# A change to a kernel

A Trainium2 kernel in raw Bass. Each change is traced through the code before it is run; then its result is given, and at the end why.

## The inputs

From the reference program:

~~~python
D_MODEL = 1024
BATCH = 1
SEQ = 256
DEPTH = 2
DEC_BATCH = 8
DEC_SEQ = 8
PAST_LEN = 1024
PAGE_SIZE = 128
N_EVEN = (DEPTH + 1) // 2
N_ODD = DEPTH // 2
HEAD_DIM = 64
BLK = 128
RMS_EPS = 1e-6
NEG = -1e30
A_Q_HEADS = D_MODEL // 128
A_KV_HEADS = A_Q_HEADS // 4
A_GQA = A_Q_HEADS // A_KV_HEADS
A_WINDOW = 128
A_Q_W = A_Q_HEADS * HEAD_DIM
A_KV_W = A_KV_HEADS * HEAD_DIM
B_WIDTH = D_MODEL // 2
B_GROUP_CH = 16
B_GROUPS = B_WIDTH // B_GROUP_CH
B_STATE = 64
C_WIDTH = D_MODEL // 2
C_BLOCKS = 8
C_BLOCK_W = C_WIDTH // C_BLOCKS
C_CONV = 4
C_POWER = 8.0
D_PAIRS = ((128, 1), (512, 4), (2048, 16))
D_N_GROUPS = 3
D_HEADS_PER = 4
D_QKV_W = D_N_GROUPS * D_HEADS_PER * HEAD_DIM
D_OUT_W = D_HEADS_PER * HEAD_DIM
T5_BUCKETS = 32
T5_MAX_DIST = 2048
T5_HEADS = A_Q_HEADS + D_N_GROUPS * D_HEADS_PER
MOE_GROUPS = 4
MOE_PER_GROUP = 4
MOE_EXPERTS = MOE_GROUPS * MOE_PER_GROUP
MOE_TOPK = 2
MOE_FF = 256
EVEN_IN = A_Q_W + 2 * A_KV_W + B_WIDTH
EVEN_OUT = A_Q_W + B_WIDTH
~~~

The reference program's inputs, by name, type and shape:

~~~text
x_prompt: float32 [1, 256, 1024]
x_sample: float32 [8, 8, 1024]
cache_a_kv: float32 [1, 8, 128, 2, 2, 64]
state_b: float32 [1, 8, 32, 64, 2]
state_c_h: float32 [1, 8, 512]
state_c_conv: float32 [1, 8, 3, 512]
cache_d_g0: float32 [1, 8, 128, 2, 4, 64]
cache_d_g1: float32 [1, 8, 512, 2, 4, 64]
cache_d_g2: float32 [1, 8, 1024, 2, 4, 64]
rel_table: float32 [32, 20]
norm_mix: float32 [2, 1024]
norm_ffn: float32 [2, 1024]
norm_final: float32 [1024]
w_in_even: float32 [1, 1024, 1280]
w_out_even: float32 [1, 1024, 1024]
sinks_a: float32 [1, 8]
s5_a_re: float32 [1, 32, 64]
s5_a_im: float32 [1, 32, 64]
s5_log_dt: float32 [1, 32]
s5_b_re: float32 [1, 32, 64, 16]
s5_b_im: float32 [1, 32, 64, 16]
s5_c_re: float32 [1, 32, 16, 64]
s5_c_im: float32 [1, 32, 16, 64]
s5_d: float32 [1, 512]
s5_glu_w: float32 [1, 512, 512]
s5_glu_b: float32 [1, 512]
w_in_odd: float32 [1, 1024, 3328]
w_out_odd: float32 [1, 768, 1024]
conv_w: float32 [1, 4, 512]
conv_b: float32 [1, 512]
gate_a_w: float32 [1, 8, 64, 64]
gate_a_b: float32 [1, 512]
gate_x_w: float32 [1, 8, 64, 64]
gate_x_b: float32 [1, 512]
lru_lambda: float32 [1, 512]
moe_router_g: float32 [2, 1024, 4]
moe_router_g_b: float32 [2, 4]
moe_router_e: float32 [2, 1024, 16]
moe_router_e_b: float32 [2, 16]
moe_w_gate: float32 [2, 16, 1024, 256]
moe_w_up: float32 [2, 16, 1024, 256]
moe_w_down: float32 [2, 16, 256, 1024]
~~~

## The kernel

This version passes the check below. Parts that the changes do not touch are left out, as marked.

~~~python
import math
from contextlib import ExitStack
import numpy as np
import concourse.bass as bass
from concourse import mybir
F32 = mybir.dt.float32
I32 = mybir.dt.int32
U32 = mybir.dt.uint32
BF16 = mybir.dt.bfloat16
ALU = mybir.AluOpType
ACT = mybir.ActivationFunctionType
AX = mybir.AxisListType
P = 128
D = 1024
KC = D // P
SEQ, NB, NS = 256, 8, 8
TOK = SEQ + NB * NS
ROWS = (P, P, NB * NS)
# ... lines 19 to 22 left out
G, GC, NST, CH = 32, 16, 64, 8
NCH = TOK // CH
PCH = SEQ // CH
PAIRS = G // 2
NBUCK = 32
A_H, D_H = 8, 4
WIN = ((128, 1), (512, 4), (2048, 16))
CACHE = (128, 512, 1024)
# ... lines 31 to 37 stand in the diff
    if n < exact:
        return n
    v = np.log(np.float32(n) / np.float32(exact)).astype(np.float32) / np.float32(math.log(2048 / exact)) * np.float32(exact)
    return min(exact + int(np.float32(v)), NBUCK - 1)
def bias_of(table, heads, dist, far, dil):
    ok = (0 <= dist) & (dist <= far) & (dist % dil == 0)
# ... lines 44 to 46 left out
class Carve:
    def __init__(self, tensor, size, at=0):
        self.tensor, self.size, self.at = tensor, size, at
    def take(self, *shape):
        n = int(np.prod(shape))
        assert self.at + n <= self.size, (self.at, n, self.size)
        ap = self.tensor[:, self.at:self.at + n]
        self.at += n
        names = "abcdef"[:len(shape)]
        if len(shape) > 1:
            ap = ap.rearrange("p (" + " ".join(names) + ") -> p " + " ".join(names),
                              **{c: s for c, s in zip(names[1:], shape[1:])})
        return ap
class Link:
    def __init__(self, eng, sem):
        self.eng, self.sem, self.n = eng, sem, 0
    def __call__(self, ins):
        self.n += 1
        ins.then_inc(self.sem, 1)
        self.eng.wait_ge(self.sem, self.n)
class Core:
    def __init__(self, nc, ctx):
        self.nc, self.ctx = nc, ctx
        sb = lambda name, shape, dt=F32: ctx.enter_context(nc.sbuf_tensor(name, shape, dt))
        self.ring = sb("ring", [P, RING * SLOT])
        self.resid = sb("resid", [P, 3, D])
        self.xnT = sb("xnT", [P, KC, TOK])
        self.ident = sb("ident", [P, P])
        self.small = sb("small", [P, 40 + 4 * KC])
        self.cols = self.small[:, 0:40]
        self.gains = self.small[:, 40:].rearrange("p (l k) -> p l k", l=4)
        self.stat = sb("stat", [P, 16])
        self.AR = 28900
# ... lines 80 to 97 stand in the diff
    def keep_sem(self, name):
        return self.nc.alloc_semaphore(name)
    def recycle(self):
# ... lines 101 to 110 left out
    def keep_clock_up(self, bank, n):
        for _ in range(n):
            self.nc.tensor.matmul(bank[:, :], self.ident[:, :], self.resid[:, 0, 0:512], start=True, stop=True)
    def slot(self, i, n=SLOT):
        at = self.items[i][0]
        if at < RING:
            return self.ring[:, at * SLOT:at * SLOT + n]
        end = self.AR - (SLOTS - 1 - at) * SLOT
# ... lines 119 to 132 stand in the diff
COL_D, COL_GLU_B, COL_CONV_W, COL_CONV_B, COL_GA_B, COL_GX_B, COL_LAM = 0, 4, 8, 24, 28, 32, 36
def norm_steps(c, block, name, gain, xn):
    nc = c.nc
    sq_ok, ms_ok, rstd_ok = c.sem(name + "_sq"), c.sem(name + "_ms"), c.sem(name + "_rstd")
    xn_ok, pe_t, own, turned = c.sem(name + "_xn"), c.sem(name + "_pe_t"), c.sem(name + "_own"), c.sem(name + "_turned")
    @block.scalar
    def _(act):
        for t, rows in enumerate(ROWS):
            nc.scalar.activation(xn[0:rows, t], c.resid[0:rows, t], ACT.Square,
# ... lines 142 to 145 left out
    def _(dve):
        v, link = nc.vector, Link(dve, own)
# ... lines 148 to 151 left out
        for t, rows in enumerate(ROWS):
            v.tensor_scalar(xn[0:rows, t], c.resid[0:rows, t], c.stat[0:rows, 6 + t:7 + t], None,
                            ALU.mult).then_inc(xn_ok, 1)
        for t, rows in enumerate(ROWS):
# ... lines 156 to 162 left out
    def _(pe):
        for t, rows in enumerate(ROWS):
# ... lines 165 to 182 left out
def even_arena(c):
    t = {}
    ar = Carve(c.arena, c.AR)
    t["qT"], t["qS"], t["kT"], t["v"] = ar.take(4, SEQ), ar.take(NB, 32), ar.take(TOK), ar.take(3, P)
    t["uT"] = ar.take(4, TOK)
    late = ar.take(640)
# ... lines 189 to 205 left out
    at = ar.at
# ... lines 207 to 209 left out
    ar = Carve(c.arena, t_end(at), at)
# ... lines 211 to 227 left out
    zero = Carve(c.ring, SLOT, 4 * D)
# ... lines 229 to 232 left out
def copy_cache(eng, dst, src, w, row, copies):
# ... lines 234 to 237 left out
    eng.dma_start(dst[:, n * row:(w - NS) * row], old[:, (NS + n) * row:w * row]).then_inc(copies, 16)
def copy_d_cache(eng, x, n, copies):
    copy_cache(eng, x[f"o_d{n}_old"], x[f"cache_d_g{n}"], CACHE[n], 2 * D_H * HD, copies)
def even_mixer_block(c, x, ev, copies, zeroed):
# ... lines 242 to 264 left out
    yT, ygT, xn, bbar, bbd, oS, vs = (ev[n] for n in ("yT", "ygT", "xn", "bbar", "bbd", "oS", "vs"))
# ... lines 266 to 268 left out
    late = ev["late"]
# ... lines 270 to 276 left out
    bank = lambda name: c.bank[BANK_JOBS.index(name) % 8]
# ... lines 278 to 281 left out
    def filled(eng, name):
        eng.wait_ge(full, BANK_JOBS.index(name) + 1)
    def emptied(eng, name):
        if name in ACT_JOBS:
            eng.wait_ge(a_empty, ACT_JOBS.index(name) + 1)
        else:
            eng.wait_ge(d_empty, DVE_JOBS.index(name) + 1)
    group = lambda j, par: 2 * j + par
    with nc.Block(no_gpsimd_drain=True) as block:
        @block.sync
        def _(sp):
            sp.dma_start(ev["in"], x["even_in"]).then_inc(ld_in, 16)
            for t, src in enumerate((x["x_prompt"][0, 0:P, :], x["x_prompt"][0, P:SEQ, :],
                                     x["x_sample"].rearrange("b s d -> (b s) d"))):
                sp.dma_start(c.resid[0:ROWS[t], t, :], src).then_inc(ld_x[t], 16)
# ... lines 297 to 299 left out
            sp.dma_start(late, x["even_late"]).then_inc(ld_late, 16)
# ... lines 301 to 305 left out
            for s in range(CH):
                sp.dma_start(U[GC * (CH - 1 - s):GC * (CH - s)],
                             bass.AP(tensor=x["u_rows"].tensor, offset=s * NCH,
                                     ap=[[TOK, GC], [GC * TOK, G], [1, NCH]])).then_inc(u_in, 16)
# ... lines 310 to 329 left out
        def _(pool):
# ... lines 331 to 359 left out
            for n in range(3):
                src, dst = ((pa, pb), (sm[20], sm[21]), (sm[22], sm[23]))[n], ((sm[20], sm[21]), (sm[22], sm[23]),
# ... lines 362 to 380 left out
            pool.dma_start(x["y_rows"].rearrange("(a q) d -> a (q d)", q=2),
                           bass.AP(tensor=x["zeros"].tensor, offset=0, ap=[[0, PAIR_ROWS // 2], [1, 2 * D]])).then_inc(zeroed, 16)
# ... lines 383 to 386 left out
        def _(pe):
# ... lines 388 to 503 left out
            pe.wait_ge(p_ok["S"], 1)
# ... lines 505 to 564 left out
        def _(act):
# ... lines 566 to 574 left out
            def square(t):
                act.wait_ge(ld_x[t], 16)
                nc.scalar.activation(xn[0:ROWS[t], t], c.resid[0:ROWS[t], t], ACT.Square,
                                     accum_out=c.stat[0:ROWS[t], t:t + 1]).then_inc(sq_ok, 1)
# ... lines 579 to 597 left out
            def queries(i):
# ... lines 599 to 601 left out
                nc.scalar.copy(qT[:, i, :], bank(f"q{i}")[:, 0:SEQ]).then_inc(a_empty, 1)
# ... lines 603 to 632 left out
            exps("S", 4, lambda n: SS[:, n // 2, n % 2, :])
# ... lines 634 to 656 left out
        def _(dve):
# ... lines 658 to 689 left out
            def gain(t):
# ... lines 691 to 737 left out
            tmp = big[:, 0:PAIRS * P].rearrange("p (j s c) -> p j s c", s=CH, c=GC)
# ... lines 739 to 743 left out
            v.tensor_tensor(wt[:, 1], wt[:, 1], tmp, ALU.add).then_inc(wt_ok, 1)
            dve.wait_ge(wt_ok, 2)
            shape = [P, PAIRS, CH + 1, GC]
            pk = [pw[:, r].unsqueeze(3).broadcast_to(shape) for r in range(2)]
            cc = [ct[:, r].unsqueeze(2).broadcast_to(shape) for r in range(2)]
            cpv = [cp[:, r].rearrange("p j (k c) -> p j k c", c=GC) for r in range(2)]
            tmp = big.rearrange("p (j k c) -> p j k c", k=CH + 1, c=GC)
            v.tensor_tensor(cpv[0], pk[0], cc[0], ALU.mult)
            link(v.tensor_tensor(tmp, pk[1], cc[1], ALU.mult))
            v.tensor_tensor(cpv[0], cpv[0], tmp, ALU.subtract).then_inc(cp_ok, 1)
# ... lines 754 to 756 left out
            v.scalar_tensor_tensor(cpv[1], cpv[1], -1.0, tmp, ALU.mult, ALU.subtract).then_inc(cp_ok, 1)
# ... lines 758 to 777 left out
            flat = lambda ap: ap.rearrange("p r j n -> p (r j n)")
# ... lines 779 to 844 left out
    c.recycle()
PAIR_ROWS = 2 * TOK
# ... lines 847 to 853 stand in the diff
    k[:, P:2 * P] = np.arange(P)[:, None] < np.arange(P)[None, :]
    k[:, 2 * P:3 * P] = 1.0
# ... lines 856 to 896 stand in the diff
    sq_ok, ms_ok, rstd_ok, xn_ok, rows_out = s("sq"), s("ms"), s("rstd"), s("xn"), s("rows_out")
    own, earg, eok, tri_ok = s("own"), s("exp_arg"), s("exp"), s("tri")
    sel_ok, pos_pe, S0_ok, S_ok, idx_pe, idx_ok = s("sel"), s("pe_pos"), s("onehot0"), s("onehot"), s("pe_idx"), s("idx")
    first_pe, xt_pe, xt_ok = s("pe_x_first"), s("pe_xT"), s("xT")
    up_pe, sg_ok, hid_ok, ht_pe, ht_ok = s("pe_up"), s("silu"), s("hidden"), s("pe_hT"), s("hT")
# ... lines 902 to 915 stand in the diff
    n_parts = len(parts)
    where = {}
    for item, k0, n in items:
        w = c.slot(item)[:, 0:n * D].rearrange("p (k n) -> p k n", k=n)
        for q in range(n):
            where[k0 + q] = w[:, q, :]
    def gathered(eng, j):
        i = (j - 1) % XG
        eng.wait_ge(c.xg_in[i], 16 * (layer * loads[i] + (j - 1) // XG + 1))
    def scattered(eng, i, n):
        eng.wait_ge(c.y_out[i], y_base[i] + 16 * n)
# ... lines 927 to 933 stand in the diff
                sp.wait_ge(xn_ok, t + 1)
                sp.dma_start(x["x_rows"][t * P:t * P + rows, :], xn[0:rows, t]).then_inc(rows_out, 16)
                if t == 0:
                    sp.wait_ge(done, 6)
# ... lines 938 to 961 stand in the diff
                pool.wait_ge(yo_a, j + 1)
                pool.wait_ge(yo_b, j + 1)
# ... lines 964 to 981 stand in the diff
            def project(t, h):
                for q in range(n_parts):
# ... lines 984 to 986 left out
            def project_samples(first, end):
                for q in range(first, end):
# ... lines 989 to 1007 left out
            def gather_first(h):
                for q in range(4 * h, 4 * h + 4):
                    for t, rows in enumerate(ROWS):
                        last = nc.tensor.matmul(c.bank[h][:, (q % 4) * P:(q % 4 + 1) * P], xn[0:rows, t, q * P:(q + 1) * P],
                                                m["Sf"][0:rows, t].rearrange("p e s -> p (e s)"), start=(t == 0), stop=(t == 2))
                last.then_inc(first_pe, 1)
            def turn(j):
# ... lines 1015 to 1021 stand in the diff
                w = [c.slot(item0 + 2 * j + i)[:, 0:KC * 2 * FF].rearrange("p (k n) -> p k n", k=KC) for i in range(2)]
                c.arrived(pe, item0 + 2 * j)
                c.arrived(pe, item0 + 2 * j + 1)
                pe.wait_ge(xt_ok, 2 * j + 2)
                for q in range(KC):
# ... lines 1027 to 1030 left out
                last.then_inc(up_pe, 1)
            def turn_hidden(j):
                pe.wait_ge(hid_ok, j + 1)
                if j >= 1:
                    pe.wait_ge(ht_ok, j)
                for f in range(2):
                    last = nc.tensor.transpose(c.bank[6][:, f * P:(f + 1) * P], hid[:, j % 2, f * P:(f + 1) * P], c.ident[:, :])
# ... lines 1038 to 1043 stand in the diff
                    pe.wait_ge(yo_b, j)
                else:
                    pe.wait_ge(idx_ok, 1)
                for h in range(2):
                    for f in range(2):
                        for i in range(2):
                            half = slice(64 * i, 64 * i + 64)
                            last = nc.tensor.matmul(c.bank[4 + h][half, :], hidT[:, j % 2, f, half],
                                                    w[i][:, f, h * 512:(h + 1) * 512], start=(f == 0), stop=(f == 1))
                last.then_inc(dn_pe, 1)
            def turn_gates():
                pe.wait_ge(gate_ok, 3)
                for t, rows in enumerate(ROWS):
# ... lines 1057 to 1078 stand in the diff
            for item, _, _ in items:
                c.arrived(pe, item)
            project(0, 0)
# ... lines 1082 to 1085 left out
            pe.wait_ge(ld, ROUTER_LOADS)
# ... lines 1087 to 1107 left out
            for j in range(PAIR_N):
                for t in range(3):
                    last = nc.tensor.matmul(c.bank[5][:, 8 * j:8 * j + 8],
                                            m["S"][:, t, 2 * j:2 * j + 2, :].rearrange("p e s -> p (e s)"),
# ... lines 1112 to 1115 left out
            for j in range(PAIR_N):
                up(j)
# ... lines 1118 to 1129 stand in the diff
                                     accum_out=c.stat[0:rows, t:t + 1]).then_inc(sq_ok, 1)
                act.wait_ge(ms_ok, t + 1)
                nc.scalar.activation(c.stat[:, 6 + t:7 + t], c.stat[:, 3 + t:4 + t], ACT.Sqrt).then_inc(rstd_ok, 1)
                act.wait_ge(rstd_ok, t + 1)
                nc.scalar.activation(xn[0:rows, t], c.resid[0:rows, t], ACT.Copy, scale=c.stat[0:rows, 6 + t:7 + t]).then_inc(xn_ok, 1)
            act.wait_ge(earg, 1)
            nc.scalar.activation(m["ge"], m["ge"], ACT.Exp).then_inc(eok, 1)
            act.wait_ge(earg, 2)
            nc.scalar.activation(m["q"], m["q"], ACT.Exp).then_inc(eok, 1)
            for j in range(PAIR_N):
                act.wait_ge(up_pe, j + 1)
                if j >= 2:
                    act.wait_ge(hid_ok, j - 1)
                nc.scalar.activation(sg[:, j % 2], c.bank[2 + j % 2][:, 0:FF], ACT.Silu).then_inc(sg_ok, 1)
# ... lines 1144 to 1150 stand in the diff
                    act.wait_ge(gate_pe, 1)
                    nc.scalar.copy(m["G"], c.bank[7][:, 0:TOK]).then_inc(gate_sb, 1)
        @block.vector
        def _(dve):
# ... lines 1155 to 1173 left out
            def first_turned(h):
                dve.wait_ge(first_pe, h + 1)
                v.tensor_tensor(xgT[:, 0, 4 * h:4 * h + 4, :], c.bank[h][:, :].rearrange("p (k r) -> p k r", k=4),
                                c.gains[:, gain, 4 * h:4 * h + 4].unsqueeze(2).broadcast_to([P, 4, P]), ALU.mult).then_inc(xt_ok, 1)
            def xg_turned(j):
                dve.wait_ge(xt_pe, j)
                if j >= 2:
                    dve.wait_ge(up_pe, j - 1)
# ... lines 1182 to 1191 left out
            dve.wait_ge(ld, ROUTER_LOADS)
# ... lines 1193 to 1206 left out
                ins = v.scalar_tensor_tensor(m["lg"][0:rows, t], c.bank[6][0:rows, 32 * t:32 * t + 20], c.stat[0:rows, 6 + t:7 + t],
                                             m["rb"][0:rows], ALU.mult, ALU.add)
            link(ins)
            link(v.tensor_copy(m["g8"][:, :, 0:4], m["lg"][:, :, 0:4]))
# ... lines 1211 to 1216 left out
            v.tensor_tensor(m["ge"], m["lg"][:, :, 0:4], m["gmax"][:, :, 0:1].broadcast_to([P, 3, 4]), ALU.subtract)\
                .then_inc(earg, 1)
            link(v.tensor_copy(m["gidx"], m["gi"].bitcast(U32)[:, :, 0]))
            link(v.tensor_tensor(m["oh"], iota[:, 0:4].unsqueeze(1).broadcast_to([P, 3, 4]),
                                 m["gidx"].unsqueeze(2).broadcast_to([P, 3, 4]), ALU.is_equal))
            link(v.tensor_tensor(m["pick"], m["lg"][:, :, 4:20].rearrange("p t (g e) -> p t e g", g=4),
                                 m["oh"].unsqueeze(2).broadcast_to([P, 3, 4, 4]), ALU.mult))
            link(v.tensor_reduce(m["e8"][:, :, 0:4], m["pick"], AX.X, ALU.add))
# ... lines 1225 to 1231 left out
                ins = v.tensor_copy(m["eid"][:, q], m["ei"].bitcast(U32)[:, :, q])
            link(ins)
            for q in range(2):
                ins = v.scalar_tensor_tensor(m["eid"][:, q], m["gidx"], 4.0, m["eid"][:, q], ALU.mult, ALU.add)
            link(ins)
            for q in range(2):
                ins = v.tensor_tensor(m["sel"][:, q], iota[:, 0:E_N].unsqueeze(1).broadcast_to([P, 3, E_N]),
                                      m["eid"][:, q].unsqueeze(2).broadcast_to([P, 3, E_N]), ALU.is_equal)
            link(ins)
            link(v.memset(m["sel"][64:P, :, 2, :], 0.0))
            v.tensor_tensor(m["sum"], m["sel"][:, 0], m["sel"][:, 1], ALU.add).then_inc(sel_ok, 1)
            v.tensor_tensor(m["q"], m["emax"][:, :, 1], m["emax"][:, :, 0], ALU.subtract).then_inc(earg, 1)
            v.tensor_copy(m["R"][:, :, :, 2], m["sel"][:, 1])
            dve.wait_ge(pos_pe, 1)
            link(v.tensor_copy(m["pos"], c.bank[7][:, 0:48].rearrange("p (t e) -> p t e", t=3)))
            link(v.scalar_tensor_tensor(m["tmp"], m["pos"], 1.0, m["sum"], ALU.add, ALU.mult))
            link(v.tensor_scalar(m["tmp"], m["tmp"], -1.0, None, ALU.add))
            v.tensor_tensor(m["Sf"], iota[:, 0:CAP].unsqueeze(1).unsqueeze(1).broadcast_to([P, 3, 2, CAP]),
                            m["tmp"][:, :, 0:2].unsqueeze(3).broadcast_to([P, 3, 2, CAP]), ALU.is_equal).then_inc(S0_ok, 1)
            for t in range(3):
                v.tensor_tensor(m["S"][:, t], iota[:, 0:CAP].unsqueeze(1).broadcast_to([P, E_N, CAP]),
                                m["tmp"][:, t].unsqueeze(2).broadcast_to([P, E_N, CAP]), ALU.is_equal).then_inc(S_ok, 1)
# ... lines 1254 to 1258 left out
                ins = v.tensor_copy(m["pq"][half], c.bank[5][half, 0:8 * PAIR_N].rearrange("p (j i q) -> p i q j", i=2, q=4)[:, i])
            link(ins)
            off, pq = m["off"], m["pq"]
# ... lines 1262 to 1266 left out
            v.tensor_copy(m["idx"].bitcast(U32), off).then_inc(idx_ok, 1)
            first_turned(1)
            dve.wait_ge(eok, 2)
            link(v.tensor_reduce(m["gs"], m["ge"], AX.X, ALU.add))
# ... lines 1271 to 1276 left out
                link(v.tensor_tensor(m["tmp"], m["sel"][:, q], m["pos"], ALU.mult))
                link(v.tensor_reduce(m["pk"][:, q], m["tmp"], AX.X, ALU.add))
            link(v.tensor_scalar(m["ok"], m["pk"], float(CAP), None, ALU.is_lt))
            link(v.tensor_tensor(m["ok"], m["ok"], m["w"], ALU.mult))
            def pair_start(j):
# ... lines 1282 to 1284 left out
                v.tensor_tensor(hid[:, j % 2], sg[:, j % 2], c.bank[2 + j % 2][:, FF:2 * FF], ALU.mult).then_inc(hid_ok, 1)
                if j + 1 < PAIR_N:
# ... lines 1287 to 1293 stand in the diff
                g7 = [m["g7"], m["g7b"]]
                for q in range(2):
                    ins = v.tensor_tensor(g7[q], m["sel"][:, q, :, E_N - 2:E_N], m["ok"][:, q].unsqueeze(2).broadcast_to([P, 3, 2]), ALU.mult)
                link(ins)
                link(v.tensor_tensor(g7[0], g7[0], g7[1], ALU.add))
                dve.wait_ge(first_pe, 2)
                for t in range(3):
                    v.tensor_tensor(m["Sf"][:, t], m["S"][:, t, E_N - 2:E_N, :], g7[0][:, t].unsqueeze(2).broadcast_to([P, 2, CAP]),
                                    ALU.mult).then_inc(gate_ok, 1)
            def rest():
                link(v.tensor_tensor(m["pk"], m["w"], m["ok"], ALU.subtract))
                link(v.tensor_tensor(m["gov"], m["sel"][:, 0], m["pk"][:, 0].unsqueeze(2).broadcast_to([P, 3, E_N]), ALU.mult))
                link(v.tensor_tensor(m["tmp"], m["sel"][:, 1], m["pk"][:, 1].unsqueeze(2).broadcast_to([P, 3, E_N]), ALU.mult))
                link(v.tensor_tensor(m["gov"], m["gov"], m["tmp"], ALU.add))
                link(v.tensor_tensor(m["gov"], m["gov"], c.stat[:, 6:9].unsqueeze(2).broadcast_to([P, 3, E_N]), ALU.mult))
                link(v.tensor_reduce(m["gs"][:, 0:1], c.bank[7][:, 64:80], AX.X, ALU.max))
                link(v.tensor_scalar(m["gs"][:, 0:1], m["gs"][:, 0:1], float(CAP), 0.0, ALU.subtract, ALU.max))
                link(v.tensor_copy(m["cnt"].bitcast(I32), m["gs"][:, 0:1]))
            def earlier_only():
                link(v.tensor_scalar(m["pk"], m["eid"], float(E_N - 2), None, ALU.is_lt))
                link(v.tensor_tensor(m["ok"], m["ok"], m["pk"], ALU.mult))
# ... lines 1315 to 1338 stand in the diff
                    v.tensor_tensor(r, c.bank[banks[h]][:, :], r, ALU.add)
    c.recycle()
    return m
def overflow_block(c, x, layer, m):
    nc = c.nc
    n = f"v{layer}_"
    w_in, up_pe, sg_ok, hid_ok = c.sem(n + "w"), c.sem(n + "pe_up"), c.sem(n + "silu"), c.sem(n + "hid")
# ... lines 1346 to 1351 left out
    with nc.Block(no_gpsimd_drain=True) as block:
        @block.sync
        def _(sp):
            with sp.If(overflow(sp) > 0):
                with sp.Fori(0, E_N) as e:
                    sp.wait_ge(added, 3 * e + 1)
                    sp.dma_start(wov, x["w_moe"][layer, bass.ds(e, 1)].rearrange("o p n -> (o p) n")).then_inc(w_in, 16)
        @block.tensor
        def _(pe):
            with pe.If(overflow(pe) > 0):
                with pe.Fori(0, E_N) as e:
                    pe.wait_ge(w_in, 16 * e + 16)
                    for t, rows in enumerate(ROWS):
# ... lines 1365 to 1368 left out
                        last.then_inc(up_pe, 1)
                        pe.wait_ge(hid2, 3 * e + t + 1)
                        for q in range(2):
                            last = nc.tensor.transpose(c.bank[4][:, q * P:(q + 1) * P], m["hid"][:, 0, q * P:(q + 1) * P], c.ident[:, :])
# ... lines 1373 to 1376 left out
                                last = nc.tensor.matmul(c.bank[5 + h][0:rows, :], m["hidT"][:, 0, q, 0:rows],
                                                        dn[:, q, h * 512:(h + 1) * 512], start=(q == 0), stop=(q == 1))
                        last.then_inc(dn_pe, 1)
        @block.scalar
        def _(act):
            with act.If(overflow(act) > 0):
                with act.Fori(0, E_N) as e:
                    for t, rows in enumerate(ROWS):
                        act.wait_ge(up_pe, 3 * e + t + 1)
# ... lines 1386 to 1388 left out
                        nc.scalar.copy(m["hidT"][:, 0].rearrange("p k m -> p (k m)"), c.bank[4][:, 0:2 * P]).then_inc(ht_ok, 1)
        @block.vector
        def _(dve):
            with dve.If(overflow(dve) > 0):
                v = nc.vector
                v.tensor_copy(m["zero"][:, 0:1], m["gov"][:, 0, 0:1]).then_inc(added, 1)
                with dve.Fori(0, E_N) as e:
                    for t, rows in enumerate(ROWS):
                        dve.wait_ge(sg_ok, 3 * e + t + 1)
                        v.tensor_tensor(m["hid"][0:rows, 0], m["sg"][0:rows, 0], c.bank[2][0:rows, FF:2 * FF], ALU.mult)\
                            .then_inc(hid_ok, 1)
                        dve.wait_ge(hid_ok, 3 * e + t + 1)
                        v.tensor_tensor(m["hid"][0:rows, 0], m["hid"][0:rows, 0],
                                        m["gov"][0:rows, t, bass.ds(e, 1)].broadcast_to([rows, FF]), ALU.mult).then_inc(hid2, 1)
# ... lines 1403 to 1428 left out
def odd_arena(c):
    ar = Carve(c.arena, c.AR - 2 * SLOT)
# ... lines 1431 to 1448 left out
    at = ar.at
    t["xp"], t["xs"] = ar.take(4, SEQ + 3), ar.take(4, NB, NS + 3)
    t["PT0"] = c.arena[:, at:at + NCHUNK * P].rearrange("p (n k) -> p n k", n=NCHUNK)
    t["state"], t["sp"], t["h0T"], t["st"] = ar.take(4, 32), ar.take(6, 4), ar.take(4, NB), ar.take(4, 36)
    t["st_s"], t["st_p0"], t["st_p1"] = ar.take(2, 3), ar.take(3, 4), ar.take(3, 4)
    at = c.AR - 2 * SLOT
    t["B"] = [c.arena[:, at:at + STREAM[1]], c.arena[:, at + STREAM[1]:at + 2 * STREAM[1]]]
# ... lines 1456 to 1462 stand in the diff
    nc = c.nc
    full, a_empty, d_empty = c.sem("o_bank_full"), c.sem("o_act_emptied"), c.sem("o_dve_emptied")
    ld, bs_in, bias_in, b_in = c.sem("o_small"), c.sem("o_bs_in"), c.sem("o_bias_in"), [c.sem(f"o_stream_in{i}") for i in range(2)]
# ... lines 1466 to 1474 left out
    xn, xc, xp, xs, r, a, ig, st = (od[n] for n in ("xn", "xc", "xp", "xs", "r", "a", "ig", "st"))
    ga, gx = (od["gates"][:, 512 * i:512 * i + 512].rearrange("p (i m) -> p i m", i=4) for i in range(2))
    S, PT, PTn, rows_o = [od["S0"], od["S1"]], [od["PT0"], od["PT1"]], od["PTn"], od["rows_o"]
# ... lines 1478 to 1487 left out
    bank = lambda name: c.bank[ODD_BANK_JOBS.index(name) % 8]
# ... lines 1489 to 1492 left out
    def filled(eng, name):
        eng.wait_ge(full, ODD_BANK_JOBS.index(name) + 1)
    def emptied(eng, name):
        if name in ODD_ACT_JOBS:
            eng.wait_ge(a_empty, ODD_ACT_JOBS.index(name) + 1)
        else:
            eng.wait_ge(d_empty, ODD_DVE_JOBS.index(name) + 1)
    def stream_in(eng, n):
        eng.wait_ge(b_in[n % 2], 16 * (n // 2 + 1))
    with nc.Block(no_gpsimd_drain=True) as block:
        @block.sync
        def _(sp):
            def stream(n):
                sp.dma_start(B[n % 2][:, 0:STREAM[n % 2]], x[("stream_a", "stream_b")[n % 2]][n // 2]).then_inc(b_in[n % 2], 16)
# ... lines 1507 to 1515 stand in the diff
            sp.dma_start(od["bias"].rearrange("p g k -> p (g k)"), x["bias_d"]).then_inc(bias_in, 16)
            sp.dma_start(x["o_c"], st.rearrange("p i n -> p (i n)")).then_inc(out, 16)
            for n, name in enumerate(("s0a", "s0c", "s1a", "s1c")):
                filled(sp, name)
                stream(2 + n)
# ... lines 1521 to 1525 left out
            sp.dma_start(x["o_d_v"][0:SEQ].rearrange("(t p) n -> p t n", p=P), vt[:, 0:2]).then_inc(out, 16)
            sp.dma_start(x["o_d_v"][SEQ:TOK], vt[0:64, 2]).then_inc(out, 16)
# ... lines 1528 to 1539 left out
        def _(pool):
# ... lines 1541 to 1545 left out
        def _(pe):
# ... lines 1547 to 1646 left out
            def sample_out(half):
# ... lines 1648 to 1654 left out
                for n in range(NCHUNK):
                    if n % 4 == 0 and n < 8:
                        stream_in(pe, 4 + 2 * half + n // 4)
                    for b in range(4):
                        src = v_big[n // 4][:, b, n % 4, :] if n < 8 else v_small[:, b, :]
# ... lines 1660 to 1683 left out
            pe.wait_ge(ld, 32)
# ... lines 1685 to 1734 left out
        def _(act):
            def square(t):
                nc.scalar.activation(xn[0:ROWS[t], t], c.resid[0:ROWS[t], t], ACT.Square,
                                     accum_out=c.stat[0:ROWS[t], t:t + 1]).then_inc(sq_ok, 1)
# ... lines 1739 to 1763 left out
            def exp_sample(half):
                act.wait_ge(arg_s, half + 1)
                nc.scalar.activation(S[half], S[half], ACT.Exp, bias=st_s[:, half, 1:2], accum_out=st_s[:, half, 2:3]).then_inc(ex_s, 1)
# ... lines 1767 to 1780 left out
            def prompt_probs(t):
                flat = prompt_t[t].rearrange("p h n k -> p (h n k)")
                for n in range((3, 6)[t]):
                    filled(act, f"w{t}{n}")
                    nc.scalar.copy(flat[:, 512 * n:512 * n + 512], bank(f"w{t}{n}")[:, :]).then_inc(a_empty, 1)
# ... lines 1786 to 1801 left out
            for i in range(4):
                filled(act, f"xr{i}")
                nc.scalar.copy(xp[:, i, 3:SEQ + 3], bank(f"xr{i}")[:, 0:SEQ])
                nc.scalar.copy(xs[:, i, :, 3:], bank(f"xr{i}")[:, SEQ:TOK].rearrange("p (b s) -> p b s", b=NB)).then_inc(a_empty, 1)
# ... lines 1806 to 1842 left out
        def _(dve):
# ... lines 1844 to 1852 left out
            def gain(t):
# ... lines 1854 to 1875 left out
            dve.wait_ge(ld, 32)
# ... lines 1877 to 2004 left out
def final_block(c, x, copies, n_copies):
# ... lines 2006 to 2008 left out
    ld, sq_ok, ms_ok, rs_ok = c.sem("f_gain"), c.sem("f_sq"), c.sem("f_ms"), c.sem("f_rstd")
    y_ok, out, own = c.sem("f_y"), c.sem("f_out"), c.sem("f_own")
    with nc.Block(no_gpsimd_drain=True) as block:
        @block.sync
        def _(sp):
            sp.dma_start(g, bass.AP(tensor=x["norm_final"].tensor, offset=0, ap=[[0, P], [1, D]])).then_inc(ld, 16)
            for t, dst in enumerate((x["y_p"][0, 0:P], x["y_p"][0, P:SEQ], x["y_s"].rearrange("b s d -> (b s) d"))):
                sp.wait_ge(y_ok, t + 1)
                sp.dma_start(dst, y[0:ROWS[t], t]).then_inc(out, 16)
# ... lines 2018 to 2020 left out
        def _(act):
            for t, rows in enumerate(ROWS):
                nc.scalar.activation(y[0:rows, t], c.resid[0:rows, t], ACT.Square, accum_out=c.stat[0:rows, t:t + 1]).then_inc(sq_ok, 1)
# ... lines 2024 to 2026 left out
        def _(dve):
# ... lines 2028 to 2032 left out
            dve.wait_ge(ld, 16)
# ... lines 2034 to 2036 left out
def program(nc, x):
    with ExitStack() as ctx:
# ... lines 2039 to 2041 left out
        x["x_rows"] = nc.dram_tensor("x_rows", (TOK, D), F32, kind="Internal").ap()
# ... lines 2043 to 2063 left out
def packed(a):
# ... lines 2065 to 2078 left out
    flat = lambda v: v.reshape(P, -1)
# ... lines 2080 to 2168 left out
~~~

## The check

Each version is built for the chip and then run in the instruction-level simulator with its race detector on. The run must end, and the outputs must be finite and agree with the reference within bounds. A version can fail by a data race, a semaphore race, a deadlock, NaN or inf, wrong values, a read of memory that it has not written, or a refusal by the build. The simulator fills memory that was never written with NaN and refuses most reads of bytes that still belong to an earlier tile.

## Change 1, to the kernel above

~~~diff
--- before.py
+++ after.py
@@ -31,7 +31,7 @@
 E_N, FF, CAP = 16, 256, 64
 PAIR_N = E_N // 2
 SLOT = 6144
-RING, SLOTS = 3, 5
+RING, SLOTS = 3, 6
 def bucket(dist):
     n = max(dist, 0)
     exact = NBUCK // 2
@@ -80,18 +80,33 @@
         self.arena = sb("arena", [P, self.AR])
         self.bank = [ctx.enter_context(nc.psum_tensor(f"bank{i}", [P, 512], F32)) for i in range(8)]
         self.ring_in = [nc.alloc_semaphore(f"ring_in{i}") for i in range(SLOTS)]
-        self.xg_in = [nc.alloc_semaphore(f"xg_in{i}") for i in range(6)]
+        self.ring_dn = [nc.alloc_semaphore(f"ring_dn{i}") for i in range(SLOTS)]
+        self.xg_in = [nc.alloc_semaphore(f"xg_in{i}") for i in range(3)]
         self.y_out = [nc.alloc_semaphore(f"y_out{i}") for i in range(2)]
         self.items, self.need, self.temp, self.cleared = None, None, [], []
     def set_items(self, items):
-        self.items, self.need = items, []
-        landed = [0] * SLOTS
-        for at, _, _ in items:
+        self.items, self.need, self.need_dn = items, [], []
+        landed, down = [0] * SLOTS, [0] * SLOTS
+        for at, n, _ in items:
             landed[at] += 16
+            down[at] += 16 * (n == SLOT)
             self.need.append(landed[at])
+            self.need_dn.append(down[at])
+    def load_up(self, sp, i):
+        at, _, src = self.items[i]
+        n = KC * 2 * FF
+        sp.dma_start(self.slot(i, n), src[:, 0:n]).then_inc(self.ring_in[at], 16)
+    def load_down(self, sp, i):
+        at, _, src = self.items[i]
+        n = KC * 2 * FF
+        sp.dma_start(self.slot(i)[:, n:SLOT], src[:, n:SLOT]).then_inc(self.ring_dn[at], 16)
     def load_item(self, sp, i):
         at, n, src = self.items[i]
-        sp.dma_start(self.slot(i, n), src).then_inc(self.ring_in[at], 16)
+        if n == SLOT:
+            self.load_up(sp, i)
+            self.load_down(sp, i)
+        else:
+            sp.dma_start(self.slot(i, n), src).then_inc(self.ring_in[at], 16)
     def sem(self, name):
         self.temp.append(self.nc.alloc_semaphore(name))
         return self.temp[-1]
@@ -119,14 +134,16 @@
         return self.arena[:, end - SLOT:end - SLOT + n]
     def arrived(self, eng, i):
         eng.wait_ge(self.ring_in[self.items[i][0]], self.need[i])
-MOE_SLOTS = ((4, 3, 2, 0, 1), (0, 1, 3, 4, 2))
+    def arrived_down(self, eng, i):
+        eng.wait_ge(self.ring_dn[self.items[i][0]], self.need_dn[i])
+MOE_SLOTS = ((5, 4, 2, 3, 0, 1), (2, 1, 4, 5, 3, 0))
 def ring_items(x):
     items = [(0, KC * 768, x["w_qkv"]), (1, KC * 512, x["w_u"]), (2, 4 * 512, x["w_glu"]),
              (0, 4 * D, x["w_out_even"][0]), (1, 4 * D, x["w_out_even"][1])]
-    items += [(MOE_SLOTS[0][e % 5], SLOT, x["w_moe"][0, e]) for e in range(E_N)]
-    items += [(3, KC * 512, x["w_xr"]), (1, KC * 512, x["w_gate_c"]), (2, KC * 768, x["w_q"]), (0, KC * 768, x["w_k"]),
-              (2, KC * 768, x["w_v"]), (2, 6 * D, x["w_out_odd"])]
-    items += [(MOE_SLOTS[1][e % 5], SLOT, x["w_moe"][1, e]) for e in range(E_N)]
+    items += [(MOE_SLOTS[0][e % 6], SLOT, x["w_moe"][0, e]) for e in range(E_N)]
+    items += [(1, KC * 512, x["w_xr"]), (1, KC * 512, x["w_gate_c"]), (0, KC * 768 - 0, x["w_q"]), (2, KC * 768, x["w_k"]),
+              (0, KC * 768, x["w_v"]), (0, 6 * D, x["w_out_odd"])]
+    items += [(MOE_SLOTS[1][e % 6], SLOT, x["w_moe"][1, e]) for e in range(E_N)]
     return items
 IT_QKV, IT_U, IT_GLU, IT_OUT_E, IT_MOE0 = 0, 1, 2, 3, 5
 IT_XR, IT_GATE, IT_Q, IT_K, IT_V, IT_OUT_O, IT_MOE1 = (IT_MOE0 + E_N + i for i in range(7))
@@ -847,7 +864,7 @@
 SKIP = 1.0e6
 ROUTER_LOADS = 16
 LAST = PAIR_N - 1
-XG = 6
+XG = 3
 def route_consts():
     k = np.zeros((P, 3 * P + 4), np.float32)
     k[:, 0:P] = np.arange(P)[None, :]
@@ -856,41 +873,44 @@
     for t in range(3):
         k[:, 3 * P + t] = t * P + np.arange(P)
     return k
-def moe_arena(c):
-    ar = Carve(c.arena, c.AR - 2 * SLOT)
-    t = {"xn": ar.take(3, D), "route_in": ar.take(3 * P + 4 + KC * 20 + 20)}
+def moe_arena(c, layer):
+    ar = Carve(c.arena, c.AR - 3 * SLOT)
+    t = {"xn": ar.take(3, D)}
+    at = ar.at
+    t["route_in"] = ar.take(3 * P + 4 + KC * 20 + 20)
     k = t["route_in"][:, 0:3 * P + 4]
     t["k"], t["rb"] = k, t["route_in"][:, 3 * P + 4 + KC * 20:3 * P + 4 + KC * 20 + 20]
     t["wr"] = t["route_in"][:, 3 * P + 4:3 * P + 4 + KC * 20].rearrange("p (k n) -> p k n", n=20)
+    late = Carve(c.arena, at + 3 * P + 4 + KC * 20 + 20, at)
+    t["G"], t["diag"] = late.take(TOK), late.take(2, 64)
     ar.at = 3904
-    t["S"] = ar.take(3 * E_N * CAP // 2).bitcast(BF16).rearrange("p (t e s) -> p t e s", t=3, e=E_N)
-    t["Sf"] = ar.take(3, 2, CAP)
+    yo = ar.take(2 * D)
+    t["yo"] = yo.rearrange("p (i d) -> p i d", i=2)
+    t["S"] = yo[:, 0:3 * E_N * CAP // 2].bitcast(BF16).rearrange("p (t e s) -> p t e s", t=3, e=E_N)
+    t["sg"] = ar.take(2, FF)
+    ar.at = 6464
     at = ar.at
-    t["G"] = ar.take(TOK)
-    t |= {"xgT": ar.take(2, KC, P), "sg": ar.take(2, FF), "hid": ar.take(2, FF), "hidT": ar.take(2, 2, P)}
-    at = ar.at
-    xg = ar.take(3, D)
-    t["xg"] = [xg[:, i] for i in range(3)] + [t["xn"][:, i] for i in range(3)]
-    flat = [t["xn"].rearrange("p t d -> p (t d)"), xg.rearrange("p t d -> p (t d)")]
-    t["own_xg"] = xg
-    t["yp"] = [[f[:, i * D:(i + 1) * D] for i in range(2)] for f in flat] + [[f[:, 2 * D:3 * D] for f in flat]]
-    t["yp2"] = [f[:, 0:2 * D] for f in flat]
-    t |= {"yo": ar.take(2, D), "lg": ar.take(3, 20), "R_room": ar.take(3 * E_N * 2), "idx": ar.take(2, PAIR_N),
-          "gmax": ar.take(3, 8), "g8": ar.take(3, 8), "gi": ar.take(3, 8), "e8": ar.take(3, 8),
-          "emax": ar.take(3, 8), "ei": ar.take(3, 8), "ge": ar.take(3, 4), "gs": ar.take(3), "gidx": ar.take(3),
-          "oh": ar.take(3, 4), "pick": ar.take(3, 4, 4), "q": ar.take(3), "r": ar.take(3), "w": ar.take(2, 3),
-          "eid": ar.take(2, 3), "sel": ar.take(2, 3, E_N), "sum_room": ar.take(3 * E_N // 2), "tri_room": ar.take(P), "pos": ar.take(3, E_N),
-          "tmp": ar.take(3, E_N), "pk": ar.take(2, 3), "ok": ar.take(2, 3), "gov": ar.take(3, E_N), "cnt": ar.take(1),
-          "zero": ar.take(E_N), "off": ar.take(2, PAIR_N), "pq": ar.take(4, PAIR_N), "g7": ar.take(3, 2), "g7b": ar.take(3, 2),
-          "diag": ar.take(2, 64)}
+    t["xgT"] = c.arena[:, at:at + 2 * D].rearrange("p (i k m) -> p i k m", i=2, k=KC)
+    ar.at += 2 * D
+    first = Carve(c.arena, at + 2 * D, at + D)
+    t |= {"lg": first.take(3, 20), "R_room": first.take(3 * E_N * 2), "gmax": first.take(3, 8), "g8": first.take(3, 8),
+          "gi": first.take(3, 8), "e8": first.take(3, 8), "emax": first.take(3, 8), "ei": first.take(3, 8), "gidx": first.take(3),
+          "oh": first.take(3, 4), "pick": first.take(3, 4, 4), "sum_room": first.take(3 * E_N // 2), "tri_room": first.take(P),
+          "off": first.take(2, PAIR_N), "pq": first.take(4, PAIR_N)}
+    t |= {"hid": ar.take(2, FF), "hidT": ar.take(2, 2, P), "Sf": ar.take(3, 2, CAP), "idx": ar.take(2, PAIR_N),
+          "ge": ar.take(3, 4), "gs": ar.take(3), "q": ar.take(3), "r": ar.take(3), "w": ar.take(2, 3),
+          "eid": ar.take(2, 3), "sel": ar.take(2, 3, E_N), "pos": ar.take(3, E_N), "tmp": ar.take(3, E_N), "pk": ar.take(2, 3),
+          "ok": ar.take(2, 3), "gov": ar.take(3, E_N), "cnt": ar.take(1), "zero": ar.take(E_N), "g7": ar.take(3, 2), "g7b": ar.take(3, 2)}
     t["sum"] = t["sum_room"].bitcast(BF16).rearrange("p (t e) -> p t e", t=3)
     t["tri"] = t["tri_room"].bitcast(BF16)
     t["R"] = t["R_room"].bitcast(BF16).rearrange("p (t e q) -> p t e q", t=3, e=E_N)
+    back = c.AR - (2, 3)[layer] * SLOT
+    t["yp"] = c.arena[:, back:back + 3 * 2 * D].rearrange("p (t m) -> p t m", t=3)
     t["wov"] = c.arena[:, c.AR - SLOT:c.AR]
     return t
 def moe_block(c, x, layer, name, parts, items, zeroed):
     nc = c.nc
-    m = moe_arena(c)
+    m = moe_arena(c, layer)
     s = lambda what: c.sem(f"m{layer}_{what}")
     ld = s("router_in")
     done, added, turned_pe, turned, lg_pe = s("pe_out"), s("added"), s("pe_t"), s("turned"), s("pe_logits")
@@ -902,14 +922,13 @@
     dn_pe, yo_a, yo_b = s("pe_down"), s("yo_lo"), s("yo_hi")
     yp_in, gate_ok, gate_pe, gate_sb, diag_ok, sum_pe = [s(f"rows_in{t}") for t in range(3)], s("gates"), s("pe_gates"), s("gates_sb"), s("diag"), s("pe_sum")
     xg_zero = s("xg_zero")
-    gain, xn, xg, xgT, yo, sg, hid, hidT = 2 + layer, m["xn"], m["xg"], m["xgT"], m["yo"], m["sg"], m["hid"], m["hidT"]
+    gain, xn, xgT, yo, sg, hid, hidT = 2 + layer, m["xn"], m["xgT"], m["yo"], m["sg"], m["hid"], m["hidT"]
     k = m["k"]
     iota, tri, ones = k[:, 0:P], m["tri"][:, 0:P], m["tri"][:, P:2 * P]
     gather_idx, scatter_idx = m["idx"].bitcast(U32)[:, 0], m["idx"].bitcast(U32)[:, 1]
-    item0, early, late = ((IT_MOE0, (2,), (3, 4)), (IT_MOE1, (), (4,)))[layer]
-    after = {j: [item0 + e for e in (2 * j + 5, 2 * j + 6) if e < E_N] for j in range(PAIR_N)}
-    if layer == 0:
-        after[5], after[6], after[7] = after[5] + [IT_XR], [IT_Q, IT_K], [IT_GATE]
+    item0, early, late = ((IT_MOE0, (2, 3), (4, 5)), (IT_MOE1, (4,), (5,)))[layer]
+    after = {j: [item0 + e for e in (2 * j + 6, 2 * j + 7) if e < E_N] for j in range(PAIR_N)}
+    odd_w = {5: [IT_XR, IT_Q], 7: [IT_K]} if layer == 0 else {}
     y_scatters = [len(range(i, LAST, 2)) for i in range(2)]
     y_base = [16 * layer * n for n in y_scatters]
     loads = [len([j for j in range(1, PAIR_N) if (j - 1) % XG == i]) for i in range(XG)]
@@ -927,7 +946,6 @@
     with nc.Block(no_gpsimd_drain=True) as block:
         @block.sync
         def _(sp):
-            sp.dma_start(m["route_in"], x["route_in"][layer]).then_inc(ld, 16)
             for e in early:
                 c.load_item(sp, item0 + e)
             for t, rows in enumerate(ROWS):
@@ -938,24 +956,25 @@
                     for e in late:
                         c.load_item(sp, item0 + e)
             for j in range(PAIR_N):
+                for item in after[j]:
+                    sp.wait_ge(up_pe, j + 1)
+                    c.load_up(sp, item)
                 sp.wait_ge(dn_pe, j + 1)
+                for item in after[j]:
+                    c.load_down(sp, item)
                 if j == LAST - 1:
                     for i in range(2):
                         scattered(sp, i, y_scatters[i])
                     rows = x["y_rows"].rearrange("(t two) d -> t (two d)", two=2)
-                    for t in range(2):
-                        sp.dma_start(m["yp2"][t], rows[t * P:(t + 1) * P, :]).then_inc(yp_in[t], 16)
-                    for q in range(2):
-                        sp.dma_start(m["yp"][2][q][0:64], rows[SEQ:TOK, q * D:(q + 1) * D]).then_inc(yp_in[2], 16)
-                for item in after[j]:
+                    for t in range(3):
+                        sp.dma_start(m["yp"][0:ROWS[t], t], rows[t * P:t * P + ROWS[t], :]).then_inc(yp_in[t], 16)
+                for item in odd_w.get(j, []):
                     c.load_item(sp, item)
         @block.gpsimd
         def _(pool):
-            nc.gpsimd.memset(m["own_xg"], 0.0).then_inc(xg_zero, 1)
-            pool.wait_ge(xg_zero, 1)
             nc.gpsimd.memset(xn[64:P, 2], 0.0).then_inc(xg_zero, 1)
             def gather(j):
-                pool.indirect_dma_start(out=xg[(j - 1) % XG], out_offset=None, in_=x["x_rows"],
+                pool.indirect_dma_start(out=xn[:, (j - 1) % XG], out_offset=None, in_=x["x_rows"],
                                         in_offset=bass.IndirectOffsetOnAxis(ap=gather_idx[:, j:j + 1], axis=0),
                                         bounds_check=TOK - 1, oob_is_err=False).then_inc(c.xg_in[(j - 1) % XG], 16)
             def scatter(j):
@@ -964,18 +983,17 @@
                 pool.indirect_dma_start(out=x["y_rows"], out_offset=bass.IndirectOffsetOnAxis(ap=scatter_idx[:, j:j + 1], axis=0),
                                         in_=yo[:, j % 2], in_offset=None, bounds_check=PAIR_ROWS - 1,
                                         oob_is_err=False).then_inc(c.y_out[j % 2], 16)
-            pool.wait_ge(xg_zero, 2)
+            pool.wait_ge(xg_zero, 1)
             pool.wait_ge(rows_out, 48)
             pool.wait_ge(idx_ok, 1)
-            for j in range(1, 4):
+            pool.wait_ge(first_pe, 2)
+            for j in range(1, 1 + XG):
                 gather(j)
-            pool.wait_ge(first_pe, 2)
-            for j in range(4, 1 + XG):
-                gather(j)
-            pool.wait_ge(xt_pe, 1)
-            gather(LAST)
             pool.wait_ge(zeroed, 16)
             for j in range(LAST):
+                if 1 + XG + j < PAIR_N:
+                    pool.wait_ge(xt_pe, j + 1)
+                    gather(1 + XG + j)
                 scatter(j)
         @block.tensor
         def _(pe):
@@ -1015,7 +1033,7 @@
                 gathered(pe, j)
                 pe.wait_ge(xt_ok, 2 * j)
                 for q in range(KC):
-                    last = nc.tensor.transpose(c.bank[q // 4][:, (q % 4) * P:(q % 4 + 1) * P], xg[(j - 1) % XG][:, q * P:(q + 1) * P],
+                    last = nc.tensor.transpose(c.bank[q // 4][:, (q % 4) * P:(q % 4 + 1) * P], xn[:, (j - 1) % XG, q * P:(q + 1) * P],
                                                c.ident[:, :])
                 last.then_inc(xt_pe, 1)
             def up(j):
@@ -1038,6 +1056,8 @@
                 last.then_inc(ht_pe, 1)
             def down(j):
                 w = [c.slot(item0 + 2 * j + i)[:, KC * 2 * FF:SLOT].rearrange("p (k n) -> p k n", k=2) for i in range(2)]
+                c.arrived_down(pe, item0 + 2 * j)
+                c.arrived_down(pe, item0 + 2 * j + 1)
                 pe.wait_ge(ht_ok, j + 1)
                 if j >= 1:
                     pe.wait_ge(yo_a, j)
@@ -1057,22 +1077,24 @@
                     last = nc.tensor.transpose(c.bank[7][:, t * P:t * P + rows], m["Sf"][0:rows, t].rearrange("p e s -> p (e s)"),
                                                c.ident[0:rows, 0:rows])
                 last.then_inc(gate_pe, 1)
+            def sum_samples():
+                pe.wait_ge(gate_sb, 1)
+                pe.wait_ge(yp_in[2], 16)
+                pe.wait_ge(diag_ok, 1)
+                pe.wait_ge(hid_ok, PAIR_N)
+                for q in range(2):
+                    for h in range(2):
+                        nc.tensor.matmul(c.bank[0][64 * h:64 * h + 64, :], m["diag"][0:64, q, :],
+                                         m["yp"][0:64, 2, q * D + h * 512:q * D + (h + 1) * 512], start=(q == 0), stop=False)
             def sum_last():
                 y7 = yo[:, LAST % 2]
-                pe.wait_ge(gate_sb, 1)
-                pe.wait_ge(yp_in[2], 32)
-                pe.wait_ge(diag_ok, 1)
-                for q in range(2):
-                    for h in range(2):
-                        nc.tensor.matmul(c.bank[3][64 * h:64 * h + 64, :], m["diag"][0:64, q, :],
-                                         m["yp"][2][q][0:64, h * 512:(h + 1) * 512], start=(q == 0), stop=False)
                 pe.wait_ge(yo_a, PAIR_N)
                 pe.wait_ge(yo_b, PAIR_N)
                 for h in range(2):
-                    last = nc.tensor.matmul(c.bank[3][64 * h:64 * h + 64, :], m["G"][:, SEQ:TOK], y7[:, h * 512:(h + 1) * 512],
+                    last = nc.tensor.matmul(c.bank[0][64 * h:64 * h + 64, :], m["G"][:, SEQ:TOK], y7[:, h * 512:(h + 1) * 512],
                                             start=False, stop=True)
                 last.then_inc(sum_pe, 1)
-                for t, banks in enumerate(((0, 1), (2, 7))):
+                for t, banks in enumerate(((1, 2), (3, 7))):
                     for h in range(2):
                         nc.tensor.matmul(c.bank[banks[h]][:, :], m["G"][:, t * P:(t + 1) * P], y7[:, h * 512:(h + 1) * 512],
                                          start=True, stop=True).then_inc(sum_pe, 1)
@@ -1118,12 +1140,15 @@
                 if j + 1 < PAIR_N:
                     turn(j + 1)
                 turn_hidden(j)
+                if j == LAST:
+                    sum_samples()
                 down(j)
                 if j == 1:
                     turn_gates()
             sum_last()
         @block.scalar
         def _(act):
+            act.dma_start(m["route_in"], x["route_in"][layer]).then_inc(ld, 16)
             for t, rows in enumerate(ROWS):
                 act.wait_ge(added, 2 * t + 2)
                 nc.scalar.activation(xn[0:rows, t], c.resid[0:rows, t], ACT.Square,
@@ -1144,7 +1169,9 @@
                 act.wait_ge(ht_pe, j + 1)
                 nc.scalar.copy(hidT[:, j % 2].rearrange("p f m -> p (f m)"), c.bank[6][:, 0:2 * P]).then_inc(ht_ok, 1)
                 act.wait_ge(dn_pe, j + 1)
-                if j >= 2:
+                if j < 2:
+                    act.wait_ge(gate_ok, 3)
+                else:
                     scattered(act, j % 2, j // 2)
                 nc.scalar.copy(yo[:, j % 2, 0:512], c.bank[4][:, :]).then_inc(yo_a, 1)
                 if j == 2:
@@ -1287,7 +1314,9 @@
                     xg_turned(j + 1)
             def pair_end(j):
                 dve.wait_ge(dn_pe, j + 1)
-                if j >= 2:
+                if j < 2:
+                    dve.wait_ge(gate_ok, 3)
+                else:
                     scattered(dve, j % 2, j // 2)
                 v.tensor_copy(yo[:, j % 2, 512:D], c.bank[5][:, :]).then_inc(yo_b, 1)
             def last_gates():
@@ -1315,24 +1344,27 @@
                 for q in range(2):
                     ins = v.tensor_tensor(m["diag"][0:64, q], c.ident[0:64, 0:64], m["ok"][0:64, q, 2:3].broadcast_to([64, 64]), ALU.mult)
                 ins.then_inc(diag_ok, 1)
+            def earlier_rows(t):
+                dve.wait_ge(yp_in[t], 16)
+                r = c.resid[:, t]
+                for q in range(2):
+                    link(v.scalar_tensor_tensor(r, m["yp"][:, t, q * D:(q + 1) * D], m["ok"][:, q, t:t + 1], r, ALU.mult, ALU.add))
             for j in range(PAIR_N):
                 pair_start(j)
                 if j == 0:
+                    last_gates()
                     rest()
-                    last_gates()
                 if j == 1:
                     earlier_only()
+                if j == LAST:
+                    earlier_rows(0)
                 pair_end(j)
-            for t in range(2):
-                dve.wait_ge(yp_in[t], 16)
-                r = c.resid[:, t]
-                for q in range(2):
-                    link(v.scalar_tensor_tensor(r, m["yp"][t][q], m["ok"][:, q, t:t + 1], r, ALU.mult, ALU.add))
+            earlier_rows(1)
             dve.wait_ge(sum_pe, 1)
             for h in range(2):
                 r = c.resid[0:64, 2, h * 512:(h + 1) * 512]
-                v.tensor_tensor(r, c.bank[3][64 * h:64 * h + 64, :], r, ALU.add)
-            for t, banks in enumerate(((0, 1), (2, 7))):
+                v.tensor_tensor(r, c.bank[0][64 * h:64 * h + 64, :], r, ALU.add)
+            for t, banks in enumerate(((1, 2), (3, 7))):
                 for h in range(2):
                     dve.wait_ge(sum_pe, 2 + 2 * t + h)
                     r = c.resid[:, t, h * 512:(h + 1) * 512]
@@ -1456,7 +1488,7 @@
     ar = Carve(c.arena, c.AR, at + 2 * STREAM[1])
     t["S0"], t["PTn"] = ar.take(NALL), ar.take(3, P)
     t["S1"] = c.ring[:, SLOT + KC * 512:SLOT + KC * 512 + NALL]
-    zero = Carve(c.ring, SLOT, 0)
+    zero = Carve(c.ring, 3 * SLOT, 2 * SLOT)
     t["s0"], t["s1"], t["pt0"] = zero.take(4, 3, P), zero.take(4, 3, 2 * P), zero.take(4, 3, P)
     return t
 def odd_mixer_block(c, x, od, copies):
@@ -1507,9 +1539,10 @@
             sp.dma_start(od["state"].rearrange("p i n -> p (i n)"), x["odd_state"]).then_inc(ld, 16)
             sp.dma_start(od["gates"], x["odd_gates"]).then_inc(ld, 16)
             sp.dma_start(bs, x["bs_d"]).then_inc(bs_in, 16)
+            stream(0)
             stream(1)
             filled(sp, "xr3")
-            stream(0)
+            c.load_item(sp, IT_GATE)
             filled(sp, "q5")
             c.load_item(sp, IT_V)
             sp.wait_ge(fin_ok, 1)
~~~

### Trace

1. Hunks in order.
- Constants: `SLOTS` 5 to 6. `RING` stays 3, so three slots now sit in the arena.
- `Core`: new semaphores `ring_dn`, `xg_in` cut to 3. `load_item` splits an item with `n == SLOT` into an up part (`ring_in`) and a down part (`ring_dn`); `need_dn` counts the latter.
- `arrived_down`, `MOE_SLOTS` and the slots in `ring_items` change.
- `XG` 6 to 3; `moe_arena` gets a new layout with many overlays.
- `moe_block`: gathers land in `xn`; `early`, `late`, `after`, `odd_w` change; `route_in` is loaded from the scalar queue; SP loads up after `up_pe`, down after `dn_pe`; `yp_in` becomes one DMA per `t`.
- `down` waits `arrived_down`; `sum_samples` moves ahead of `down(7)` into bank 0; the other sums go to banks 1, 2, 3, 7.
- `yo` copies 0 and 1 wait `gate_ok` 3; `last_gates` moves before `rest`; `earlier_rows(0)` moves ahead of `pair_end(7)`.
- Odd mixer: `zero` moves to slot 2, `stream(0)` moves earlier, `IT_GATE` is loaded after `xr3`.

2. Slot addresses. `end = self.AR - (SLOTS - 1 - at) * SLOT` gives slot 5 = 22756..28900, slot 4 = 16612..22756, slot 3 = 10468..16612. The old slots 4 and 3 had the addresses of the new 5 and 4. Layer 0 items 0 and 1 go to slots 5 and 4, so they keep the old addresses 22756 and 16612.

3. Arena sum. `xn` 0..3072, `route_in` to 3640 (388+160+20 = 568). `late` takes 384+128 = 512 of those 568. `yo` is 3904..5952, `sg` to 6464, `xgT` 6464..8512. `first` starts at 7488 and takes 60+96+24·6+3+12+48+24+128+16+32 = 563 of 1024. The rest runs from 8512 to 10250, below 10468. It fits.

4. Does `S` (3904..5440) die before `yo` is written? `yo[0]` and half of `yo[1]` overlay it. Its last printed reader is `v.tensor_tensor(m["Sf"][:, t], m["S"][:, t, E_N - 2:E_N, :], ...)`, which increments `gate_ok`. Both copies for `j < 2` carry `wait_ge(gate_ok, 3)`. PE's reads of `S` precede `idx_ok`. Closed.

5. `rest` now follows `last_gates` and reads `c.bank[7][:, 64:80]`, while `turn_gates` writes bank 7 after `gate_ok` 3. Can they meet? `turn_gates` runs after `down(1)`, which waits `yo_b` 1. That comes from `pair_end(0)`, after `rest` on the vector queue, and `link` has waited for the bank read. Closed.

6. Gathers. The first three write `xn[:, 0..2]` after `rows_out` 48 and `first_pe` 2, the two printed readers of the old `xn`. `gather(4 + j)` waits `xt_pe` j+1: gather 4 reuses buffer 0, which `turn(1)` read; gather 7 waits `xt_pe` 4 for the buffer of gather 4. `loads` are 3, 2, 2 for the three semaphores. Closed.

7. Weight reuse in the MoE loop. For j = 0, items 6 and 7 have the slots of items 0 and 1. The up part 0..4096 is overwritten after `up_pe` 1, the down part 4096..6144 after `dn_pe` 1. For j = 4, items 14 and 15; for j = 7, none. `up` waits `arrived` and `down` waits `arrived_down`. Closed for expert items.

8. `yp` in layer 0 is slot 4: its last item is 13, pair 6, and the load follows `dn_pe` 7. In layer 1 it is slot 3: last item 10, pair 5. The samples' sum into bank 0 waits `hid_ok` 8, which comes after `xg_turned(7)` read bank 0 in `pair_start(6)`. Its `yp_in[2]` depends on scatter 6 and pair 6, not on `down(7)`, so no cycle appears.

9. `odd_w`: XR goes to slot 1 (last item 11, pair 5) and Q to slot 0 (last item 10, pair 5), both after `dn_pe` 6. K goes to slot 2 (item 14, pair 7), after `dn_pe` 8. GATE shares slot 1 with XR and is loaded after `filled(sp, "xr3")`. `zero` is 1536+3072+1536 = 6144, exactly slot 2. Whether the writes there wait for the reads of K is in left-out lines.

10. Which items take the new split? The test is `if n == SLOT`, and SLOT is 6144. `KC * 768` = 8·768 = 6144, and `6 * D` = 6144. So `w_qkv`, `w_q`, `w_k`, `w_v` and `w_out_odd` satisfy it too, not only the experts. For them `load_up` writes columns 0..4096 and increments `ring_in`; `load_down` writes 4096..6144 and increments `ring_dn`. `set_items` counts them the same way, so the semaphore totals agree and no later expert wait is short.

11. Who waits for the second part of these five? `arrived` waits only `self.ring_in[...]`. `arrived_down` is called in the diff only in `down(j)`, on `item0 + 2 * j + i`, the experts. The name is new, so unchanged lines cannot call it. Printed consumer: in `moe_block`, `for item, _, _ in items: c.arrived(pe, item)` followed by `project(0, 0)`. The rows come from `where[k0 + q] = w[:, q, :]` with `w = c.slot(item)[:, 0:n * D]`. The layer 1 output weight is 6·D wide, so rows q = 4 and 5 are columns 4096..6144, the part signalled only on `ring_dn[0]`.

12. Could the first part's arrival imply the second's? `load_down` is issued after `load_up`, on the same queue, as a separate DMA. The Trainium skill's DMA page says completion is not FIFO per issuing engine and only the full increment shows that a DMA's data landed. The up semaphore at its target says nothing of a later DMA. Could another wait cover it? The waits printed in `moe_block` before `project` name only `ring_in`, and an expert's later `arrived_down` on that slot comes after the read; the odd mixer's waits are partly in left-out lines.

13. Earlier instance: `w_qkv` is item 0 in slot 0 and 6144 wide. Its load and reads are in left-out lines; if loaded by `load_item`, PE would meet the same gap at the start, on bytes still unwritten. `IT_V` has a printed `c.load_item(sp, IT_V)`, so its last 2048 columns are split as well, and no unchanged line can name `ring_dn`.

14. Weighing. Layout, expert reuse, gathers, banks and the moved sums hold as far as printed. The fault is the split applied to every 6144-column item while non-expert readers wait for the first 4096 columns only. Where no other wait covers them, the write by the down DMA and the PE reads of those bytes are unordered on every schedule. An actual early read could meet unwritten bytes or stale weights, but the unordered pair itself is a data race on SBUF. Forecast: a data race, probably at the first such projection weight.

Verdict before the run: it fails with a data race (chance of passing: 6 in 100).

### Result

The version failed with a data race.

~~~text
RaceCondition: Single-core race (core 0)
READ(ring) without proper synchronization with prior op WRITE(ring) that updates ring_dn0 to 16, but this READ only waited on ring_dn0 >= 0. The prior op is SDMA packets on HWDGE queue of SP (qSPDynamicHW) engines 0,1,2,3,4,5,6,7,8,9,10,11,12,13,14,15 (#7 on engine 0).
Prior Instruction I-59 :  SP DMACopy out=[dt.float32@ring_set+4096:[[18432, 128], [1, 2048]]] in=[dt.float32@in_w_qkv_set+4096:[[6144, 128], [1, 2048]]] queue=qSPDynamicHW mode=Copy oob_is_err=True cce_op=AluOpType.bypass single_packet=False ant_dge_precooked=True  update:S[ring_dn0]+=16
Current Instruction I-377 :  PE Matmult out=[dt.float32@bank2_set:[[512, 128], [1, 320]]] in=[dt.float32@xnT_set+1920:[[2560, 128], [1, 320]], dt.float32@ring_set+4608:[[18432, 128], [1, 128]]] start_tensor_calc=False stop_tensor_calc=False tile_size=(128, 128) tile_position=(0, 0) 
~~~

## Trying a fix

Steps 10 to 13 found it, step 13 the instance: I-59 is the down part of `w_qkv`, I-377 reads ring column 4608 having waited `ring_dn0` >= 0. Only experts may be split; by index, in `set_items` and `load_item`, all five wide projections are mended.

~~~diff
--- before.py
+++ after.py
@@ -88,9 +88,11 @@
         self.items, self.need, self.need_dn = items, [], []
         landed, down = [0] * SLOTS, [0] * SLOTS
-        for at, n, _ in items:
+        for i, (at, _, _) in enumerate(items):
             landed[at] += 16
-            down[at] += 16 * (n == SLOT)
+            down[at] += 16 * self.is_expert(i)
             self.need.append(landed[at])
             self.need_dn.append(down[at])
+    def is_expert(self, i):
+        return any(first <= i < first + E_N for first in (IT_MOE0, IT_MOE1))
     def load_up(self, sp, i):
         at, _, src = self.items[i]
@@ -103,5 +105,5 @@
     def load_item(self, sp, i):
         at, n, src = self.items[i]
-        if n == SLOT:
+        if self.is_expert(i):
             self.load_up(sp, i)
             self.load_down(sp, i)
~~~

Each wide projection again lands in one DMA that raises `ring_in` by 16, so `arrived` covers all 6144 columns. `need_dn` counts experts alone, matching the remaining increments, and experts keep their split. The `ring_in` totals do not change. The remaining risk is a fault that the first one hid, in the overlays of `moe_arena`, the odd mixer's slot 2 or its left-out waits; the printed orders there appear sound, so passing is more likely than not. Chance of passing: 77 in 100.

The patched version passed the check.

The run bears out the cause, and the patch cures the fault: each item that is not an expert has one full increment on `ring_in` to wait for, while the experts keep the change's split. It gives up an up part of the wide projections that could be awaited alone. Their readers could instead call `arrived_down`, beside `c.arrived(pe, item)` for one, but others are in left-out lines. The patched version was not run on a chip.

## Why change 1 failed

The rule that decides is from the Trainium skill's DMA page: only the full increment shows that a DMA's data has landed, and completion is not FIFO per issuing engine; so the up part's increment on `ring_in` says nothing of the later down part.

Before the change one DMA per item, `self.slot(i, n), src`, carried all of its columns under `ring_in`, so `arrived` covered every reader that calls it.

A chip could be harmed too, since the matmul may read columns that have not landed (not run).

The trace in hindsight. Steps 10 to 13 decided it.

Step 3 is false in "`late` takes 384+128 = 512": TOK is 256 + 64 = 320, so it takes 448 of 568; the fit stands.

Step 13 rested on left-out lines for the load and reads of `w_qkv`; the failing run settles that the item is split and its later columns are read unprotected. Step 9 left the writes to slot 2 open. The race message does not settle it; the patched version keeps that layout and passed, so the check found no fault there.

To carry over. When a load is split in two by a size test, list every item of that size and check that each of its readers is ordered after the full increment of every part that it reads, not only the readers the split was meant for. A reader of the first part alone, such as `up`, needs only the first part's semaphore.
